# A change to a kernel

A Trainium2 kernel in raw Bass. Each change is traced through the code before it is run; then its result is given, and at the end why.

## The inputs

From the reference program:

~~~python
D_MODEL = 1024
BATCH = 1
SEQ = 512
DEPTH = 1
HEAD_DIM = 64
NSA_HEADS = D_MODEL // (2 * HEAD_DIM)
NSA_KV_GROUPS = max(1, NSA_HEADS // 4)
NSA_HPG = NSA_HEADS // NSA_KV_GROUPS
NSA_CMP_LEN = 32
NSA_CMP_STRIDE = 16
NSA_CMP_HID = 128
NSA_SEL_BLOCK = 64
NSA_SEL_TOP = 16
NSA_WINDOW = 512
NSA_Q_CHUNK = 64
MOBA_HEADS = D_MODEL // (2 * HEAD_DIM)
MOBA_BLOCK = 256
MOBA_TOP = 3
MOBA_Q_CHUNK = 32
N_EXPERTS = 32
TOP_K = 4
D_FF = 1024
SWIGLU_LIMIT = 7.0
SWIGLU_ALPHA = 1.702
MOE_BLOCK = 128
EPS = 1e-6
NEG = -1e30
FORCE_SCORE = 1e4
NSA_W = NSA_HEADS * HEAD_DIM
NSA_KV_W = NSA_KV_GROUPS * HEAD_DIM
MOBA_W = MOBA_HEADS * HEAD_DIM
MIX_W = NSA_W + MOBA_W
IN_WIDTHS = (NSA_W, NSA_KV_W, NSA_KV_W, NSA_KV_W, NSA_KV_W, NSA_KV_W, NSA_KV_W,
             3 * NSA_HEADS, MOBA_W, MOBA_W, MOBA_W)
IN_W = sum(IN_WIDTHS)
_gather_blocks = jax.vmap(jax.vmap(lambda blocks, idx: blocks[idx]))
CONV_C = 1024
CONV_W = 31
FOX_HEADS = 16
FOX_HD = 64
Q_BLOCK = 128
def setup_inputs(seed=0):
    out = dict(first_inputs(seed))
    for name, value in second_inputs(seed + 1).items():
        if name != "x":
            out[name + "_2"] = value
    return out
def setup_inputs(seed=0):
    import zlib
    import numpy as np
    out = dict(_drawn_inputs(seed))
    spreads = {}
    factors = {'ln1_g': 7.255,
     'ln2_g': 2.974,
     'nsa_q_gain': 8.0,
     'nsa_k_gain': 8.0,
     'moba_q_gain': 8.0,
     'moba_k_gain': 8.0,
     'router_b': 3.07,
     'exp_b1': 7.301,
     'exp_b2': 34.404,
     'norm1_g_2': 3.031,
     'conv_ln_g_2': 19.917,
     'conv_ln_b_2': 21.136,
     'normf_g_2': 8.233,
     'conv_b_2': 8.0,
     'norm2_g_2': 7.295}
    for name, (base, spread) in spreads.items():
        noise = np.random.default_rng([zlib.crc32(name.encode()), seed]).standard_normal(out[name].shape)
        drawn = base * np.exp(spread * noise) if base else spread * noise
        out[name] = jnp.asarray(drawn.astype(out[name].dtype))
    for name, factor in factors.items():
        out[name] = (out[name] * factor).astype(out[name].dtype)
    return out
~~~

## The kernel

This version passes the check below. Parts that the changes do not touch are left out, as marked.

~~~python
import math
from contextlib import ExitStack
import concourse.bass as bass
from concourse import mybir
F32 = mybir.dt.float32
F32R = mybir.dt.float32r
BF16 = mybir.dt.bfloat16
U32 = mybir.dt.uint32
I32 = mybir.dt.int32
ALU = mybir.AluOpType
ACT = mybir.ActivationFunctionType
AX = mybir.AxisListType.X
P = 128
D = 1024
S = 512
# ... lines 16 to 21 left out
W = 512
SLOTS = 4
# ... lines 24 to 29 left out
N_EXP, TOP_K, FF = 32, 4, 1024
MAX_BLOCKS = (S * TOP_K + N_EXP * (P - 1)) // P
CONV_W = 31
FOX_HEADS = 16
PEER_HEADS, PEER_TOPK, PEER_KEYS = 8, 16, 128
# ... lines 35 to 65 left out
    at, cols = 0, []
# ... lines 67 to 74 left out
        self.eng, self.sem, self.n, self.base = eng, sem, 0, 0
# ... lines 76 to 90 left out
class Env:
    def __init__(self, nc, ctx, d):
# ... lines 93 to 95 left out
        self.ring = ctx.enter_context(nc.sbuf_tensor("ring", [P, 2 * SLOTS, 2048], F32))
# ... lines 97 to 102 left out
        self.used = self.used_dve = 0
    def const(self, name, rows=P):
        at, n = CONST_COLS[name]
        return self.consts[0:rows, at:at + n]
    def slot(self, i):
# ... lines 108 to 117 left out
        own, sem = (self.of_dve, self.a_used) if by_dve else (self.of_pe, self.w_used)
# ... lines 119 to 129 left out
def stage(nc, name, held=()):
    ctx = ExitStack()
    sb = lambda n, shape, dt=F32: ctx.enter_context(nc.sbuf_tensor(f"{name}_{n}", shape, dt))
    ps = lambda n, shape, dt=F32: ctx.enter_context(nc.psum_tensor(f"{name}_{n}", shape, dt))
    sems = list(held)
    def sem(n):
        sems.append(nc.alloc_semaphore(f"{name}_{n}"))
        return sems[-1]
# ... lines 138 to 144 left out
class Pieces:
    def __init__(self, env, name, ctx):
        nc, at = env.nc, env.ring_at
        self.env = env
# ... lines 149 to 151 left out
        self.landed = [nc.alloc_semaphore(f"{name}_landed{i}") for i in range(RAW)]
        self.hi_done, self.lo_done, self.used, self.summed = (nc.alloc_semaphore(f"{name}_{n}") for n in ("hi_done", "lo_done", "used", "summed"))
# ... lines 154 to 170 left out
        own, sem = (self.of_dve, self.summed) if by_dve else (self.of_pe, self.used)
# ... lines 172 to 178 left out
    def round(self, act):
# ... lines 180 to 186 left out
        self.env.nc.scalar.activation(self.hi[:, m % RAW, 0:n], self.raw[:, i % RAW, 0:n], ACT.Copy).then_inc(self.hi_done, 1)
    def split(self, dve):
# ... lines 189 to 192 left out
        dve.wait_ge(self.hi_done, m + 1)
        self.env.nc.vector.tensor_tensor(self.lo[:, i % RAW, 0:n], self.raw[:, i % RAW, 0:n], self.hi[:, m % RAW, 0:n].bitcast(F32), ALU.subtract
                                         ).then_inc(self.lo_done, 1)
    def round_part(self, act, q):
# ... lines 197 to 199 left out
        if q == 0:
            act.wait_ge(self.landed[i % RAW], 16 * (i // RAW + 1))
            act.wait_ge(self.used, self.rounds - RAW + 1)
        ins = self.env.nc.scalar.activation(self.hi[:, self.rounds % RAW, cut], self.raw[:, i % RAW, cut], ACT.Copy)
        if q == 3:
            ins.then_inc(self.hi_done, 1)
            self.rounds += 1
    def split_part(self, dve, q):
# ... lines 208 to 211 left out
        if q == 0:
            dve.wait_ge(self.hi_done, m + 1)
        ins = self.env.nc.vector.tensor_tensor(self.lo[:, i % RAW, cut], self.raw[:, i % RAW, cut], self.hi[:, m % RAW, cut].bitcast(F32), ALU.subtract)
        if q == 3:
            ins.then_inc(self.lo_done, 1)
            self.splits += 1
    def take(self, pe):
# ... lines 219 to 221 left out
        pe.wait_ge(self.lo_done, m + 1)
# ... lines 223 to 235 left out
class Tiles:
    def __init__(self, nc, pieces, acc, done):
        self.nc, self.pieces, self.acc, self.done, self.ends = nc, pieces, acc, done, []
    def half(self, pe, ht, half, freed=None, n_freed=0, after=None, order=range(NT), before={}, arrived=None):
        w = self.pieces.take(pe)
        cols = w[0].shape[2]
        for t in order:
# ... lines 243 to 252 left out
            if t == NT - 1:
                last.then_inc(self.pieces.used, 1)
# ... lines 255 to 263 left out
    def ready(self, eng, j, t):
        if t < NT - 1:
            eng.wait_ge(self.done, (NT - 1) * j + t + 1)
        else:
            eng.wait_ge(self.pieces.used, self.ends[j])
# ... lines 269 to 283 left out
def first_norm(env, mod, c_act, ht, z, pieces):
    nc, d = env.nc, env.d
    ctx, sb, ps, sem = stage(nc, "ada")
    ON_DVE, ON_PE = ((0, 1, 2), (4, 5, 6)), ((3,), (7,))
    B_SCALE, G_AT = KC, 2 * KC
    with ctx:
# ... lines 290 to 299 left out
        (c_landed, x_landed, b_landed, gb_landed, const_landed, cleared, cond, eps_set, own_ok, squared, root, recip, normed_act, normed_dve, gb_turn, turn, moved,
         cols_ok, exact_ok, hi_ok, lo_ok, act_chain, chain_s) = (sem(n) for n in (
# ... lines 302 to 328 left out
        def _(act):
# ... lines 330 to 340 left out
            for t in range(2):
                nc.scalar.activation(normed(t), env.x[:, t, :], ACT.Copy, scale=rstd[:, t:t + 1]).then_inc(normed_act, 1)
            for n in range(2 * NT):
                q, t = n // NT, n % NT
                act.wait_ge(turn, n + 1)
                nc.scalar.activation(x_t[:, 4 * q:4 * q + 4, t * P:(t + 1) * P], turned[:, t, :].rearrange("p (k c) -> p k c", k=4), ACT.Copy).then_inc(moved, 1)
# ... lines 347 to 356 left out
        def _(dve):
            chain = Chain(dve, chain_s)
            def sum_rows(n, half):
# ... lines 360 to 366 left out
                if half:
                    dve.sem_inc(own_ok, 1)
            def col_of(n):
# ... lines 370 to 377 left out
                else:
                    dve.sem_inc(cols_ok, 1)
            def scaled(k):
                q = k // 4
                nc.vector.tensor_scalar(exact(k), x_t[:, k, :], cols[:, 2 * q, k % 4:k % 4 + 1], cols[:, 2 * q + 1, k % 4:k % 4 + 1], ALU.mult, ALU.add
                                        ).then_inc(exact_ok, 1)
            def rest(k):
                dve.wait_ge(hi_ok, k + 1)
                dve.wait_ge(exact_ok, k + 1)
# ... lines 387 to 467 left out
def project_and_compress(env, mod, c_act, ht, z, kct, vc, gs, pieces):
    nc, d = env.nc, env.d
    ctx, sb, ps, sem = stage(nc, "in1")
    PAIRS = CMP_LEN // 2
    with ctx:
# ... lines 473 to 621 left out
        def _(dve):
# ... lines 623 to 636 left out
            def square_sums(j):
                for i in of_tile(j):
# ... lines 639 to 644 left out
                    dve.sem_inc(summed, 1)
# ... lines 646 to 655 left out
            def keys():
# ... lines 657 to 663 left out
                dve.sem_inc(k_sums, 1)
            def scale_keys():
# ... lines 666 to 670 left out
                dve.sem_inc(normed, 1)
# ... lines 672 to 681 left out
            dve.sem_inc(paired, 1)
# ... lines 683 to 725 left out
def attention(env, name, zs, heads, fill=None, loads=None, act_between=None, dve_between=None):
    nc = env.nc
    ctx, sb, ps, sem = stage(nc, name)
    zq, zk, zv = zs
    UNITS, STEPS = 2 * NT, 2 * NT * len(heads)
    with ctx:
# ... lines 732 to 783 left out
        def _(pe):
# ... lines 785 to 805 left out
            def value(g):
# ... lines 807 to 859 left out
        def _(act):
            def operand_out(i, m):
# ... lines 862 to 864 left out
                nc.scalar.activation(dst, turn_bank(i, m)[0:AUG, :], ACT.Copy).then_inc(tq_moved, 1)
            for m in range(len(heads[0].operands)):
                operand_out(0, m)
            for g in range(STEPS):
# ... lines 869 to 880 left out
                if n == 7 and heads[i].cmp:
                    act.wait_ge(tq_turn, turn_of(i) + 1)
                    nc.scalar.activation(ct[0:N_CMP, :], tq[0:N_CMP, :], ACT.Copy).then_inc(tq_moved, 1)
        @block.vector
        def _(dve):
# ... lines 886 to 897 left out
            def finish(i, n):
# ... lines 899 to 902 left out
                if not head.cmp:
                    if n == 2:
                        chain(nc.vector.tensor_tensor(result(i, 0), own[:, 0], bc(r[:, 0]), ALU.mult))
                    if n == 3:
                        chain(nc.vector.tensor_tensor(result(i, 1), own[:, 1], bc(r[:, 1]), ALU.mult))
                        dve.sem_inc(o_free, 1)
                    return
                if n == 1:
# ... lines 911 to 916 left out
                    dve.sem_inc(c_free, 1)
# ... lines 918 to 921 left out
                if n == 3:
                    chain(nc.vector.tensor_tensor(o1[:], o1[:], o2[:], ALU.add))
                    chain(nc.vector.tensor_tensor(o2[:], own[:, 1], bc(wgt[:, 2]), ALU.mult))
                    dve.sem_inc(o_free, 1)
# ... lines 926 to 980 left out
def first_mixer(env, mod, y_dram, blocks):
    nc = env.nc
    step = nc.alloc_semaphore("late_step")
    with nc.sbuf_tensor("gs", [P, NT, 24], F32) as gs, nc.sbuf_tensor("kct", [P, GROUPS, N_CMP], F32) as kct, \
            nc.sbuf_tensor("c_act", [P, KC], F32) as c_act, nc.sbuf_tensor("vc", [P, GROUPS, HD], F32) as vc:
        z_at = -(-nc.sbuf_base // 32) * 32
        with ExitStack() as C, nc.sbuf_tensor("z1", [P, NT, IN1], F32) as z:
# ... lines 988 to 990 left out
            with nc.sbuf_tensor("spare1", [P, 8192], F32) as env.spare:
                ht_lo = nc.alloc_sbuf_tensor_at("ht1_lo", [P, KC, S], F32R, offset=at + 4096 * 4)
                with nc.sbuf_tensor("ht1", [P, KC, S], F32R) as ht_hi:
# ... lines 994 to 1000 left out
MAX_OVER = MAX_BLOCKS - N_EXP
# ... lines 1002 to 1012 left out
def load_chunk(env, sp, e, kind, n, slot, landed):
    sp.dma_start(env.ring[:, slot, :].rearrange("p (a n) -> p a n", a=2),
                 expert_rows(env.d, e, kind, n).rearrange("(a p) n -> p a n", p=P)).then_inc(landed[slot], 16)
def output_and_route(env, z, zr, chunk_cols, ht_lo, pieces, mod, m, scratch_at):
    nc, d = env.nc, env.d
    ctx, sb, ps, sem = stage(nc, "out1")
# ... lines 1019 to 1021 left out
    with ctx:
# ... lines 1023 to 1102 left out
        def _(pe):
# ... lines 1104 to 1106 left out
            def chunk(t, j, kk):
                last = product(nc, acc[:, t % 2 * 2 + j, :], (hi(t, kk), lo(t, kk)), tuple(a[:, kk % 4, :] for a in weights[2 * j + kk // 4]),
                               kk == 0, kk == KC - 1)
                if kk == KC - 1:
                    last.then_inc(done, 1)
# ... lines 1112 to 1213 left out
        def _(act):
# ... lines 1215 to 1217 left out
            def cast_bias(rows):
                nc.scalar.activation(m["parts"][0:rows], biases[0:rows], ACT.Copy).then_inc(cast, 1)
            for n in range(KC):
                act.wait_ge(turn, n + 1)
                nc.scalar.activation(zr[:, :, H1 + n * P:H1 + (n + 1) * P], tp2[:, n % 2, :].rearrange("p (t c) -> p t c", t=NT), ACT.Copy).then_inc(hi_ok, 1)
# ... lines 1223 to 1247 left out
            for n in range(4):
                act.wait_ge(m["landed"][n], 16)
                nc.scalar.activation(first_hi[:, n, :], env.ring[:, n, :], ACT.Copy).then_inc(m["hi_done"], 1)
            for q in range(2):
                act.wait_ge(x_turn, q + 1)
                nc.scalar.activation(xt_hi[:, 4 * q:4 * q + 4, :], tp2[:, q, :].rearrange("p (k c) -> p k c", k=4), ACT.Copy).then_inc(x_hi, 1)
        @block.vector
        def _(dve):
            chain = Chain(dve, chain_s)
            ALL = [P, N, N_EXP]
            def pick(t):
                dve.wait_ge(logits, t + 1)
                chain(nc.vector.tensor_tensor(lg[:], lps, rb[:], ALU.add))
                dve.sem_inc(lg_read, 1)
# ... lines 1262 to 1289 left out
            for t in range(NT):
# ... lines 1291 to 1297 left out
                dve.sem_inc(acc_free, 1)
# ... lines 1299 to 1338 left out
            dve.sem_inc(first_ok, 1)
# ... lines 1340 to 1382 left out
            dve.sem_inc(celled, 1)
# ... lines 1384 to 1401 left out
def expert_blocks(env, slots, expert_at, over_expert, n_over, row_pick, parts, h_dram, y_dram, landed, rows_at, col_ready, gathered, hi_done, lo_done, w_hi, w_lo, bend, first_x_lo, first_xt):
    nc, d = env.nc, env.d
    ctx, sb, ps, sem = stage(nc, "moe")
    SL = 8
    with ctx:
# ... lines 1407 to 1409 left out
        xt = [first_xt, [sb("xt_hi_b", [P, KC, P], F32R), sb("xt_lo_b", [P, KC, P], F32R)]]
# ... lines 1411 to 1414 left out
        lin = sb("lin", [P, FF])
        hidt = [sb("hidt_hi", [P, KC, P], F32R), sb("hidt_lo", [P, KC, P], F32R)]
        part_at.append(place_at())
        y = sb("y", [P, D]); pick = [sb(f"pick_{u}", [P, P], BF16) for u in "ab"]
        assert rows_at + HI_AT == -(-nc.sbuf_base // 32) * 32
        sb("hi_room", [P, SL, 2048])
        g_part, l_part, y_part = (nc.alloc_sbuf_tensor_at(f"moe_{n}_part", [P, FF], F32R, offset=at) for n, at in zip("gly", part_at))
        glu_ps = ps("glu_ps", [P, 2, W]); lin_ps = ps("lin_ps", [P, 2, W]); yp = ps("yp", [P, 2, W]); tp = ps("tp", [P, 2, W])
        (used, x_turn, x_hi, x_lo, g_done, l_done, glu_done, sig_done, lin_done, hid_done,
         h_turn, h_hi, h_lo, pick_ready, y_moved, stored, tick) = (sem(n) for n in (
            "used", "x_turn", "x_hi", "x_lo", "g_done", "l_done", "glu_done", "sig_done",
# ... lines 1426 to 1432 stand in the diff
        to_first = sb("to_first", [P, P], F32R)
        flat = lambda bank, rows=P: bank[0:rows].rearrange("p q n -> p (q n)")
        order = [("g", n) for n in range(4)] + [("y", n) for n in range(4)] + [("l", n) for n in range(4)]
        ending = order[0:4] + order[8:12] + order[4:8]
        at = lambda i, j: 8 + 12 * i + j
        slot_of = lambda par, j: (12 * par + j) % SL
        @block.sync
        def _(sp):
            def expert(b):
                return sp.value_load(expert_at[0:1, span(b, 1)], min_val=0, max_val=N_EXP - 1)
            def stream(i, par, kinds):
                e_now, e_next = expert(i), expert(i + 1)
                for j, (kind, n) in enumerate(kinds):
                    sp.wait_ge(used, 12 * i + j + 1)
                    load_chunk(env, sp, e_next if kind != "y" else e_now, kind, n, slot_of(par, j), landed)
# ... lines 1448 to 1454 left out
            for n in range(4):
                sp.wait_ge(used, 12 * (N_EXP - 1) + n + 1)
                load_chunk(env, sp, e_last, "y", n, slot_of(1, n), landed)
            sp.wait_ge(tables, 1)
            n = sp.value_load(n_over[0:1, 0:1], min_val=0, max_val=1)
            with sp.If(n > 0):
                with sp.Fori(0, MAX_OVER) as o:
                    e = sp.value_load(over_expert[0:1, bass.ds(o, 1)], min_val=0, max_val=N_EXP - 1)
                    for j in range(12):
                        sp.wait_ge(used, MAIN_CHUNKS + o * 12 + max(j - SL + 1, 0))
                        load_chunk(env, sp, e, "gly"[j // 4], j % 4, j % SL, landed)
            sp.sem_inc(tick, 1)
        @block.gpsimd
        def _(pool):
            def gather(i, rows=P):
                nc.gpsimd.tensor_copy(col[:], slots[:, span(i, 1)]).then_inc(col_ready, 1)
                pool.wait_ge(col_ready, i + 1)
                pool.sem_inc(tick, 1)
                nc.gpsimd.indirect_dma_start(xg[0:rows], None, h_dram, bass.IndirectOffsetOnAxis(col[0:rows, 0:1], 0)).then_inc(gathered, 16)
            def next_rows(b, rows):
                pool.wait_ge(gathered, b * 16)
                pool.sem_inc(tick, 1)
                pool.wait_ge(x_turn, b * 2)
                pool.sem_inc(tick, 1)
                gather(b, rows)
            pool.sem_inc(x_turn, 2)
            pool.wait_ge(x_turn, 2)
            pool.sem_inc(col_ready, 1)
# ... lines 1483 to 1490 left out
            with pool.If(n > 0):
                with pool.Fori(0, MAX_OVER) as o:
                    pool.wait_ge(gathered, o * 16 + N_EXP * 16)
                    pool.sem_inc(tick, 1)
                    pool.wait_ge(x_turn, o * 2 + N_EXP * 2)
                    pool.sem_inc(tick, 1)
                    gather(o + N_EXP)
            pool.sem_inc(tick, 1)
        @block.tensor
        def _(pe):
# ... lines 1501 to 1506 left out
            def turn_few_rows(b):
                pe.wait_ge(gathered, b * 16 + 16)
                pe.sem_inc(tick, 1)
# ... lines 1510 to 1512 left out
            def turn_hidden(b):
                pe.wait_ge(hid_done, b + 1)
                for q in range(2):
                    for j in range(4):
                        last = nc.tensor.transpose(tp[:, q, j * P:(j + 1) * P], lin[:, (4 * q + j) * P:(4 * q + j + 1) * P], ident)
                    last.then_inc(h_turn, 1)
            def turn_few_hidden(b):
                pe.wait_ge(hid_done, b + 1)
                pe.sem_inc(tick, 1)
                for k in range(KC):
                    last = nc.tensor.transpose(tp[:, 0, k * HALF:(k + 1) * HALF], lin[0:HALF, k * P:(k + 1) * P], ident[0:HALF, 0:HALF])
                last.then_inc(h_turn, 2)
            def few_chunk(s, slot, n, both, bank):
                pe.wait_ge(lo_done, s + 1)
                for a in range(2):
                    k = 2 * n + a
                    for w in (w_hi, w_lo):
                        for q in range(2):
                            last = nc.tensor.matmul(bank[:, q, :], both[:, k, :], w[:, slot, a * D + q * W:a * D + (q + 1) * W],
                                                    start=k == 0 and w is w_hi, stop=k == KC - 1 and w is w_lo)
                last.then_inc(used, 1)
            def add_part(part, bank):
                for q in range(2):
                    last = nc.tensor.matmul(bank[:, q, :], to_first[:], part[:, q * W:(q + 1) * W], start=False, stop=True, skip_group_check=True)
                return last
            def chunk(s, slot, n, lhs, bank):
                pe.wait_ge(lo_done, s + 1)
                for a in range(2):
                    k = 2 * n + a
                    for l, w in ((0, w_hi), (0, w_lo), (1, w_hi)):
                        for q in range(2):
# ... lines 1544 to 1549 stand in the diff
                return last
            def to_small(i, n_small, first=False):
                b = i + 1
                pe.wait_ge(x_lo, b * 2 + 2)
                pe.wait_ge(glu_done, b)
                for j in range(4):
                    few_chunk(at(i, j), slot_of(0, j), j, xt[1][0], glu_ps)
                    if j == 1:
                        if not first:
                            pe.wait_ge(y_parted, n_small)
# ... lines 1560 to 1564 left out
                for j in range(4):
                    chunk(at(i, 4 + j), slot_of(0, 4 + j), j, hidt, yp)
                    if j == 0:
                        turn_rows(b + 1)
                    if j == 1:
                        pe.wait_ge(g_parted, n_small + 1)
# ... lines 1571 to 1573 left out
                for j in range(4):
                    few_chunk(at(i, 8 + j), slot_of(0, 8 + j), j, xt[1][0], lin_ps)
            def from_small(i, n_small, few_next=True):
                b = i + 1
                pe.wait_ge(x_lo, b * 2 + 2)
                pe.wait_ge(glu_done, b)
                for j in range(4):
                    chunk(at(i, j), slot_of(1, j), j, xt[0], glu_ps)
                    if j == 1:
                        pe.wait_ge(l_parted, n_small + 1)
                        bias(lin_ps, 1, FF, True)
                        add_part(l_part, lin_ps).then_inc(l_done, 1)
                pe.wait_ge(pick_ready, b + 1)
# ... lines 1587 to 1594 stand in the diff
                bias(lin_ps, 0, FF).then_inc(l_done, 1)
                pe.wait_ge(h_lo, b * 2)
                pe.wait_ge(y_moved, b)
                for j in range(4):
                    few_chunk(at(i, 8 + j), slot_of(1, 8 + j), j, hidt[0], yp)
                    if j == 0 and not few_next:
                        turn_rows(b + 1)
            def last_step(i):
                b = i + 1
                pe.wait_ge(x_lo, b * 2 + 2)
                pe.wait_ge(glu_done, b)
                for j in range(4):
                    chunk(at(i, j), slot_of(0, j), j, xt[1], glu_ps)
# ... lines 1608 to 1614 left out
                for j in range(4):
                    chunk(at(i, 4 + j), slot_of(0, 4 + j), j, xt[1], lin_ps)
                bias(lin_ps, 1, FF).then_inc(l_done, 1)
                pe.wait_ge(h_lo, b * 2)
                pe.wait_ge(y_moved, b)
                for j in range(4):
                    chunk(at(i, 8 + j), slot_of(0, 8 + j), j, hidt, yp)
# ... lines 1622 to 1628 left out
            for w in (w_hi, w_lo):
                if w is w_lo:
                    pe.wait_ge(lo_done, 1)
# ... lines 1632 to 1635 left out
            last.then_inc(used, 1)
# ... lines 1637 to 1643 left out
            for j in range(4):
                chunk(4 + j, 4 + j, j, xt[0], lin_ps)
            bias(lin_ps, 0, FF).then_inc(l_done, 1)
# ... lines 1647 to 1654 left out
            with pe.If(n > 0):
                with pe.Fori(0, MAX_OVER) as o:
# ... lines 1657 to 1662 left out
                    for j in range(8):
                        chunk(o * 12 + MAIN_CHUNKS + j, j, j % 4, xt[0], (glu_ps, lin_ps)[j // 4])
                    bias(glu_ps, 0, 0).then_inc(g_done, 1)
                    bias(lin_ps, 0, FF).then_inc(l_done, 1)
                    turn_hidden(b)
                    pe.wait_ge(h_lo, b * 2 + 2)
                    pe.wait_ge(y_moved, b + 1)
                    for j in range(4):
                        chunk(o * 12 + MAIN_CHUNKS + 8 + j, j, j, hidt, yp)
            keep_busy(nc, env, glu_ps[:, 0, :], 4)
        @block.scalar
        def _(act):
            def round_rows(b, u):
                for q in range(2):
                    act.wait_ge(x_turn, b * 2 + q + 1)
                    nc.scalar.activation(xt[u][0][:, 4 * q:4 * q + 4, :], tp[:, q, :].rearrange("p (k c) -> p k c", k=4), ACT.Copy).then_inc(x_hi, 1)
            def round_few_rows(b):
                act.wait_ge(x_turn, b * 2 + 2)
                nc.scalar.activation(xt[1][0][:, :, 0:HALF], tp[:, 1, :].rearrange("p (k c) -> p k c", k=KC), ACT.Copy).then_inc(x_hi, 2)
            def round_few_hidden(b):
                act.wait_ge(h_turn, b * 2 + 2)
                nc.scalar.activation(hidt[0][:, :, 0:HALF], tp[:, 0, :].rearrange("p (k c) -> p k c", k=KC), ACT.Copy).then_inc(h_hi, 2)
            def round_hidden(b, dst=hidt):
                for q in range(2):
                    act.wait_ge(h_turn, b * 2 + q + 1)
                    nc.scalar.activation(dst[0][:, 4 * q:4 * q + 4, :], tp[:, q, :].rearrange("p (k c) -> p k c", k=4), ACT.Copy).then_inc(h_hi, 1)
# ... lines 1689 to 1694 stand in the diff
                nc.scalar.activation(sig[0:rows], flat(glu_ps, rows), ACT.Sigmoid, scale=1.702).then_inc(sig_done, 1)
            def glu_part(b, chunks):
                act.wait_ge(used, chunks)
                act.wait_ge(glu_done, b)
                nc.scalar.activation(g_part[:], flat(glu_ps), ACT.Copy).then_inc(g_parted, 1)
            def lin_part(b, chunks):
                act.wait_ge(used, chunks)
                act.wait_ge(h_turn, b * 2)
                nc.scalar.activation(l_part[:], flat(lin_ps), ACT.Copy).then_inc(l_parted, 1)
            def rows_part(b, chunks):
                act.wait_ge(used, chunks)
                act.wait_ge(stored, b * 16 + 16)
                nc.scalar.activation(y_part[:], flat(yp), ACT.Copy).then_inc(y_parted, 1)
            def few_rows_out(b, n_small):
                act.wait_ge(y_done, n_small + 1)
                nc.scalar.activation(y[0:HALF], flat(yp, HALF), ACT.Copy).then_inc(y_moved, 1)
                act.wait_ge(y_moved, b + 2)
                act.dma_start(y_dram[span(b * P, HALF), :], y[0:HALF]).then_inc(stored, 16)
            def rows_out(b, chunks):
                act.wait_ge(used, chunks)
                act.wait_ge(stored, b * 16 + 16)
                nc.scalar.activation(y[:], yp[:].rearrange("p q n -> p (q n)"), ACT.Copy).then_inc(y_moved, 1)
                act.wait_ge(y_moved, b + 2)
                act.dma_start(y_dram[span(b * P, P), :], y[:]).then_inc(stored, 16)
            def to_small(i, eights, n_small, first=False):
                b = i + 1
                for j in range(12):
                    round_chunk(slot_of(0, j), (eights + (8 + j) // SL + 1) * 16)
                    if j == 2 and not first:
                        rows_part(i - 1, at(i, 0))
                    if j == 4:
                        round_hidden(i)
                        if not first:
                            few_rows_out(i - 1, n_small - 1)
                    if j == 6:
# ... lines 1730 to 1742 stand in the diff
                        round_few_hidden(i)
                        gate_of(b)
                    if j == 9 and few_next:
                        round_few_rows(b + 1)
                if not few_next:
                    round_rows(b + 1, 1)
            def last_step(i):
                b = i + 1
                for j in range(12):
                    round_chunk(slot_of(0, j), (at(i, j) // SL + 1) * 16)
# ... lines 1753 to 1759 left out
                for j in range(4):
                    round_chunk(slot_of(1, j), (at(b, j) // SL + 1) * 16)
                    if j == 1:
                        round_hidden(b, xt[0])
                rows_out(i, at(i, 12))
                rows_out(b, at(b, 4))
            act.sem_inc(y_moved, 1)
            act.sem_inc(stored, 16)
            act.sem_inc(x_hi, 2)
            nc.scalar.activation(to_first[:], env.consts[:, at_ident + HALF:at_ident + HALF + P], ACT.Copy).then_inc(shifter, 1)
            for j in range(4, 7):
                round_chunk(j, 16)
# ... lines 1772 to 1783 left out
            with act.If(n > 0):
                with act.Fori(0, MAX_OVER) as o:
                    b = o + N_EXP
                    round_rows(b, 0)
                    for j in range(8):
                        round_chunk(j, o * (32 if j < 4 else 16) + (main + 1) * 16)
                    gate_of(b)
                    for j in range(4):
                        round_chunk(j, o * 32 + (main + 2) * 16)
                    round_hidden(b)
                    rows_out(b, o * 12 + MAIN_CHUNKS + 12)
            act.wait_ge(stored, n * (16 * MAX_OVER) + (N_EXP + 1) * 16)
            act.sem_inc(tick, 1)
        @block.vector
        def _(dve):
# ... lines 1799 to 1801 left out
            def rest_of_few_rows(b):
                dve.wait_ge(x_hi, b * 2 + 2)
                nc.vector.tensor_tensor(xt[1][0][:, :, HALF:P], tp[:, 1, :].rearrange("p (k c) -> p k c", k=KC), xt[1][0][:, :, 0:HALF].bitcast(F32), ALU.subtract).then_inc(x_lo, 2)
            def rest_of_few_hidden(b):
                dve.wait_ge(h_hi, b * 2 + 2)
                nc.vector.tensor_tensor(hidt[0][:, :, HALF:P], tp[:, 0, :].rearrange("p (k c) -> p k c", k=KC), hidt[0][:, :, 0:HALF].bitcast(F32), ALU.subtract).then_inc(h_lo, 2)
            def rest_of_rows(b, u):
                for q in range(2):
                    dve.wait_ge(x_hi, b * 2 + q + 1)
                    cut = slice(4 * q, 4 * q + 4)
                    nc.vector.tensor_tensor(xt[u][1][:, cut, :], tp[:, q, :].rearrange("p (k c) -> p k c", k=4), xt[u][0][:, cut, :].bitcast(F32), ALU.subtract).then_inc(x_lo, 1)
            def rest_of_hidden(b, dst=hidt):
                for q in range(2):
                    dve.wait_ge(h_hi, b * 2 + q + 1)
                    cut = slice(4 * q, 4 * q + 4)
                    nc.vector.tensor_tensor(dst[1][:, cut, :], tp[:, q, :].rearrange("p (k c) -> p k c", k=4), dst[0][:, cut, :].bitcast(F32), ALU.subtract).then_inc(h_lo, 1)
# ... lines 1818 to 1823 stand in the diff
            def hidden(b, rows=P):
                dve.wait_ge(l_done, b + 1)
                nc.vector.tensor_scalar(lin[0:rows], flat(lin_ps, rows), GLU_MAX + 1.0, 1.0 - GLU_MAX, ALU.min, ALU.max).then_inc(lin_done, 1)
                dve.wait_ge(lin_done, b + 1)
                dve.wait_ge(glu_done, b + 1)
                nc.vector.scalar_tensor_tensor(lin[0:rows], glu[0:rows], GATED_MAX, lin[0:rows], ALU.min, ALU.mult).then_inc(hid_done, 1)
            def to_small(i, first=False):
                b = i + 1
                pick_row(b, 1, HALF)
                for j in range(12):
                    rest_of_chunk(at(i, j), slot_of(0, j))
                    if j == 0 and first:
                        hidden(i)
                    if j == 4:
                        rest_of_hidden(i)
                    if j == 8:
                        rest_of_rows(b + 1, 0)
                    if j == 10:
                        gate_glu(b, HALF)
            def from_small(i, few_next=True):
# ... lines 1844 to 1850 stand in the diff
                        rest_of_few_hidden(i)
                    if j == 8:
                        gate_glu(b)
                    if j == 9 and few_next:
                        rest_of_few_rows(b + 1)
                    if j == 11:
                        hidden(b)
                if not few_next:
                    rest_of_rows(b + 1, 1)
            def last_step(i):
                b = i + 1
                pick_row(b, 1)
                for j in range(12):
                    rest_of_chunk(at(i, j), slot_of(0, j))
# ... lines 1865 to 1870 left out
                rest_of_hidden(b, xt[0])
                for j in range(4):
                    rest_of_chunk(at(b, j), slot_of(1, j))
            chain = Chain(dve, chain_s)
            def overflow_tables():
                chain(nc.vector.tensor_tensor(early_end, bend[:].unsqueeze(1).to_broadcast([P, MAX_OVER, N_EXP]),
                                              env.const("iota")[:, 0:MAX_OVER].unsqueeze(2).to_broadcast([P, MAX_OVER, N_EXP]), ALU.is_le))
                chain(nc.vector.tensor_reduce(ebf[:], early_end, AX, ALU.add))
                chain(nc.vector.tensor_scalar(ebf[:], ebf[:], float(N_EXP - 1), None, ALU.min))
                chain.also(nc.vector.tensor_copy(over_expert[:], ebf[:]))
                chain(nc.vector.tensor_scalar(row_pick[:, N_EXP:MAX_BLOCKS], ebf[:], env.const("expert_of_row"), None, ALU.is_equal))
                chain(nc.vector.tensor_scalar(ebf[:, 0:1], bend[:, N_EXP - 1:N_EXP], 0.0, None, ALU.is_gt))
                chain(nc.vector.tensor_copy(n_over[:], ebf[:, 0:1]))
                dve.sem_inc(tables, 1)
            dve.sem_inc(x_lo, 2)
# ... lines 1886 to 1914 left out
            dve.sem_inc(tick, 1)
C2_GATE, C2_Q, C2_F, C2_GA, C2_GB = D, 2 * D, 5 * D, 5 * D + FOX_HEADS, 6 * D + FOX_HEADS
PAD = CONV_W - 1
def combine_and_norm(env, one, gate, dest, y_dram, g_row, got_rows, ht, early, pieces, gain, first_loads):
    nc = env.nc
    ON_PE = TOP_K - 1
    ctx, sb, ps, sem = stage(nc, "norm3")
    with ctx:
# ... lines 1923 to 1928 left out
        landed, b2_landed, mixed, mix_turn, mix_ok, diag_ok, summed, added, root, eps_set, ready, turn, hi_ok, lo_ok, act_s, chain_s = (sem(n) for n in (
            "landed", "b2_landed", "mixed", "mix_turn", "mix_ok", "diag_ok", "summed", "added", "root", "eps_set", "ready", "turn", "hi_ok", "lo_ok", "act_chain", "chain"))
# ... lines 1931 to 1935 left out
        bank = lambda n: turned[:, n % 4, :].rearrange("p (k c) -> p k c", k=4)
# ... lines 1937 to 1950 left out
        def _(act):
            chain = Chain(act, act_s)
            for n in range(NT * ON_PE):
                nc.scalar.activation(diag[:, n, :], env.const("ident"), ACT.Copy, scale=gate[:, n // ON_PE, n % ON_PE:n % ON_PE + 1]).then_inc(diag_ok, 1)
                if n == 2 * ON_PE - 1:
                    act.wait_ge(mix_turn, 1)
                    nc.scalar.activation(mix_t, turned[0:N_EXP, 0, :].rearrange("e (t c) -> e t c", t=NT), ACT.Copy).then_inc(mix_ok, 1)
            act.wait_ge(eps_set, 1)
            chain(nc.scalar.activation(junk[:], eps[:], ACT.Sqrt))
            for t in range(NT):
# ... lines 1961 to 1965 left out
                for n in range(2 * t, 2 * t + 2):
                    act.wait_ge(turn, n + 1)
                    nc.scalar.activation(place(ht[0], n), bank(n), ACT.Copy).then_inc(hi_ok, 1)
        @block.vector
        def _(dve):
            chain = Chain(dve, chain_s)
            def rest(t):
                for n in range(2 * t, 2 * t + 2):
                    dve.wait_ge(hi_ok, n + 1)
                    nc.vector.tensor_tensor(place(ht[1], n), bank(n), place(ht[0], n).bitcast(F32), ALU.subtract).then_inc(lo_ok, 1)
# ... lines 1976 to 2037 left out
def conv_and_qkv(env, pieces, ht, zq, zk, zv, conv, glu, sg_dram, aug_q, aug_k, later_loads):
    nc, d = env.nc, env.d
    ctx, sb, ps, sem = stage(nc, "conv")
    H = FOX_HEADS
    with ctx:
# ... lines 2043 to 2060 left out
        value = lambda p, c: (val if p % 2 == 0 else acc)[:, c, :]
# ... lines 2062 to 2077 left out
        def _(pe):
            for p in range(KC // 2):
# ... lines 2080 to 2085 left out
                last.then_inc(pieces.used, 1)
                w = pieces.take(pe)
                for c in range(2):
                    for k in range(KC):
                        last = product(nc, gate(p, c), tuple(a[:, k, c * P:(c + 1) * P] for a in w), tuple(a[:, k, :] for a in ht), k == 0, k == KC - 1)
                    last.then_inc(gate_done if c == 0 else pieces.used, 1)
# ... lines 2092 to 2121 left out
        def _(act):
# ... lines 2123 to 2137 left out
            for p in range(KC // 2):
                for c in range(2):
# ... lines 2140 to 2144 left out
                    else:
                        act.wait_ge(pieces.used, begin + 2 * p + 2)
# ... lines 2147 to 2180 left out
        def _(dve):
            chain = Chain(dve, chain_s)
            taken = [0]
            def glu_of(n):
                dve.wait_ge(sig_done, n + 1)
                nc.vector.tensor_tensor(glu[:, n, PAD:PAD + S], value(n // 2, n % 2), sig[:, n % 2, :], ALU.mult).then_inc(glu_done, 1)
# ... lines 2187 to 2211 left out
            for c in range(RAW, 26):
# ... lines 2213 to 2221 left out
                if c == 14:
# ... lines 2223 to 2226 left out
                    dve.sem_inc(mins, 1)
                if c == 16:
                    dve.wait_ge(exped, 1)
                    chain(nc.vector.tensor_scalar(ls[:], ls[:], 1.0, None, ALU.add))
                    dve.sem_inc(plus, 1)
                if c == 17:
# ... lines 2233 to 2235 left out
                    dve.sem_inc(lsd, 1)
# ... lines 2237 to 2257 left out
def second_mixer(env, m, y_dram, routed):
    nc, d = env.nc, env.d
    C = ExitStack()
    with C:
        sb = lambda n, shape, dt=F32: C.enter_context(nc.sbuf_tensor(n, shape, dt))
        pieces = Pieces(env, "mix2", None)
        at = -(-nc.sbuf_base // 32) * 32
# ... lines 2265 to 2272 left out
        got_rows, sga, env.spare = laid("got_rows", 2, [P, NT * TOP_K, D]), laid("sga", 5, [P, NT, D]), laid("spare2", 0, [P, 2 * piece])
# ... lines 2274 to 2300 left out
        self.both, self.i = both, i
# ... lines 2302 to 2306 left out
def join_and_peer(env, pieces, o, conv, conv_hi, conv_lo, sga, sg_dram, at):
    nc, d = env.nc, env.d
    ctx, sb, ps, sem = stage(nc, "last", pieces.semaphores)
    K, SL, GR = PEER_TOPK, 8, 2
# ... lines 2311 to 2315 left out
    with ctx:
# ... lines 2317 to 2349 left out
        slot = lambda n: rows[n % SL // (SL // 2)][:, n % (SL // 2), :]
        banks = ps("banks", [P, 8, W])
        acc, tp = banks[:, 0:NT, :], banks[:, NT:8, :]
# ... lines 2353 to 2357 left out
        landed, done, freed, conv_ok, cut_ok, row_turn, hi_ok, lo_ok, mixed = (sem(f"join_{n}") for n in (
            "landed", "done", "freed", "conv_ok", "cut_ok", "turn", "hi_ok", "lo_ok", "mixed"))
# ... lines 2360 to 2365 left out
        gathered = [sem(f"gathered{s}") for s in range(SL)]
# ... lines 2367 to 2375 left out
        def _(sp):
# ... lines 2377 to 2392 left out
            sp.wait_ge(pieces.used, n_pieces - 3)
            query_tile(2)
            sp.wait_ge(pieces.used, n_pieces - 1)
            query_tile(3)
            sp.wait_ge(pieces.used, n_pieces)
# ... lines 2398 to 2406 left out
        def _(pool):
            for u in range(UNITS):
                pool.wait_ge(chosen, u + 1)
                for s in range(K):
                    n = u * K + s
                    if SL // 2 <= n < SL - 1:
                        pool.wait_ge(done, out_done + (2, 5, 6)[n - SL // 2])
                    if n == SL - 1:
                        pool.wait_ge(pieces.used, n_pieces)
                    if n >= SL:
                        pool.wait_ge(v_used, n - SL + 1)
                    nc.gpsimd.indirect_dma_start(slot(n), None, d["peer_uv"],
                                                 bass.IndirectOffsetOnAxis(ids[:, u % 4, s:s + 1], 0)).then_inc(gathered[n % SL], 16)
        @block.tensor
        def _(pe):
# ... lines 2422 to 2501 left out
            mix(0, 0, 3, hind).then_inc(pieces.used, 1)
            mix(0, 1, 1, every).then_inc(done, 1)
            mix(0, 1, 2, every).then_inc(done, 1)
            mix(0, 1, 3, every).then_inc(pieces.used, 1)
# ... lines 2506 to 2512 left out
            mix(1, 0, 3, every).then_inc(pieces.used, 1)
            mix(1, 1, 3, every).then_inc(pieces.used, 1)
# ... lines 2515 to 2517 left out
            for u in range(UNITS):
# ... lines 2519 to 2521 left out
                for g in range(GROUPS_OF):
                    for s in range(g * GR, (g + 1) * GR):
# ... lines 2524 to 2529 left out
                        if final:
                            pe.wait_ge(v_used, n + 1)
                            pe.sem_inc(t_done, 1)
# ... lines 2533 to 2554 left out
        def _(act):
            chain = Chain(act, act_s)
            def rows_out(first):
                for n in range(first, first + 4):
                    act.wait_ge(row_turn, n + 1)
                    nc.scalar.activation(ht3[0].rows(n % KC), tp[:, n % 4, :].rearrange("p (t c) -> p t c", t=NT), ACT.Copy).then_inc(hi_ok, 1)
# ... lines 2561 to 2583 left out
            for k in range(KC):
                nc.scalar.activation(conv_hi[:, k, :], conv[:, k, :], ACT.Copy).then_inc(conv_ok, 1)
# ... lines 2586 to 2602 left out
            for u in range(UNITS):
                t, head = u // PEER_HEADS, u % PEER_HEADS
                for g in range(GROUPS_OF):
                    n = u * K + g * GR
                    one = 1 if u == UNITS - 1 and g == GROUPS_OF - 1 else GR
                    for n in range(n, n + GR, one):
                        act.wait_ge(dotted, n + one)
                        nc.scalar.activation(act_out[:, n % SL:n % SL + one], dot[:, n % SL:n % SL + one], ACT.Gelu_apprx_tanh).then_inc(gelu, 1)
# ... lines 2611 to 2646 left out
            act.sem_inc(last_squared, 1)
# ... lines 2648 to 2650 left out
        def _(dve):
            chain = Chain(dve, chain_s)
            def rows_lo(first):
                for n in range(first, first + 4):
                    dve.wait_ge(hi_ok, n + 1)
                    nc.vector.tensor_tensor(ht3[1].rows(n % KC), tp[:, n % 4, :].rearrange("p (t c) -> p t c", t=NT), ht3[0].rows(n % KC).bitcast(F32), ALU.subtract).then_inc(lo_ok, 1)
# ... lines 2657 to 2669 left out
            def choose(u, part):
                p = u % 2
                if part == 0:
# ... lines 2673 to 2675 left out
                    dve.sem_inc(seen, 1)
# ... lines 2677 to 2702 left out
            def take(n, t):
                dve.wait_ge(gathered[n % SL], (n // SL + 1) * 16)
                left = slot(n)[:, 0:D]
                nc.vector.tensor_tensor_reduce(left, left, h(t), 1.0, 0.0, ALU.mult, ALU.add, dot[:, n % SL:n % SL + 1]).then_inc(dotted, 1)
# ... lines 2707 to 2764 left out
            dve.wait_ge(pieces.used, n_pieces - 2)
# ... lines 2766 to 2774 left out
            dve.wait_ge(pieces.used, n_pieces)
# ... lines 2776 to 2824 left out
            dve.sem_inc(last_summed, 1)
# ... lines 2826 to 2828 left out
def build(nc, d):
    with ExitStack() as ctx:
        env = Env(nc, ctx, d)
# ... lines 2832 to 2835 left out
        moe, _, _, sem = stage(nc, "blocks")
        def blocks():
            sb = lambda n, shape, dt=F32: moe.enter_context(nc.sbuf_tensor(n, shape, dt, side="right"))
            return {"y_dram": y_dram, "h_dram": nc.dram_tensor("h_rows", (S, D), F32, kind="Internal").ap(),
# ... lines 2840 to 2844 left out
                    "hi_done": sem("hi_done"), "lo_done": sem("lo_done"),
                    "w_hi": nc.alloc_sbuf_tensor_at("moe_w_hi", [P, 2 * SLOTS, 2048], F32R, offset=rows_at + HI_AT),
                    "w_lo": nc.alloc_sbuf_tensor_at("moe_w_lo", [P, 2 * SLOTS, 2048], F32R, offset=env.ring_at),
                    "landed": [sem(f"landed{c}") for c in range(2 * SLOTS)]}
# ... lines 2849 to 2893 left out
~~~

## The check

Each version is built for the chip and then run in the instruction-level simulator with its race detector on. The run must end, and the outputs must be finite and agree with the reference within bounds. A version can fail by a data race, a semaphore race, a deadlock, NaN or inf, wrong values, a read of memory that it has not written, or a refusal by the build. The simulator fills memory that was never written with NaN and refuses most reads of bytes that still belong to an earlier tile. The race detector takes semaphore waits and drains, with what follows from them, as order. Queue order serves between TensorE's matmuls and transposes, except in the row-tile case below; on another engine it does not order a compute instruction's write after an earlier compute instruction's read, whatever the distance. It also counts as data races, when nothing orders them, two engines on one PSUM bank and 32-partition quadrant, reads included; two matmuls from different row tiles of one tiling mode into one bank and quadrant; and two Pool instructions in which different Q7 cores both read or both write the same 16 partitions, the cores being counted from each operand's start partition. A wait on an engine's compute instruction covers its earlier compute instructions. Most reads of SBUF or PSUM bytes last written under another tensor's name are refused, padding included.

## Change 1, to the kernel above

~~~diff
--- before.py
+++ after.py
@@ -1426,7 +1426,7 @@
             "lin_done", "hid_done", "h_turn", "h_hi", "h_lo", "pick_ready", "y_moved", "stored", "tick"))
         g_parted, l_parted, y_parted, y_done, blank, shifter = (sem(n) for n in ("g_parted", "l_parted", "y_parted", "y_done", "blank", "shifter"))
         tables = sem("tables"); chain_s = sem("chain")
-        early_end = lin[:, 0:MAX_OVER * N_EXP].rearrange("p (o e) -> p o e", o=MAX_OVER); ebf = sb("ebf", [P, MAX_OVER])
+        early_end = lin[:, 0:MAX_OVER * N_EXP].rearrange("p (o e) -> p o e", o=MAX_OVER); ebf = sb("ebf", [P, MAX_OVER]); x_exact = sb("x_exact", [P, 2, P]); exact_ok = sem("exact_ok")
         block = ctx.enter_context(nc.Block())
         ident = env.const("ident")
         at_ident = CONST_COLS["ident"][0]
@@ -1544,6 +1544,13 @@
                             last = nc.tensor.matmul(bank[:, q, :], lhs[l][:, k, :], w[:, slot, a * D + q * W:a * D + (q + 1) * W],
                                                     start=k == 0 and l == 0 and w is w_hi, stop=bank is yp and k == KC - 1 and l == 1)
                 last.then_inc(used, 1)
+            def exact_chunk(s, slot, n, bank):
+                pe.wait_ge(lo_done, s + 1)
+                for a in range(2):
+                    k = 2 * n + a
+                    for q in range(2):
+                        last = nc.tensor.matmul(bank[:, q, :], x_exact[:, a, :], env.ring[:, slot, a * D + q * W:a * D + (q + 1) * W], start=k == 0, stop=False)
+                last.then_inc(used, 1)
             def bias(bank, u, c0, open_again=False):
                 for q in range(2):
                     last = nc.tensor.matmul(bank[:, q, :], pick[u][0:96, :], parts[0:96, c0 + q * W:c0 + (q + 1) * W], start=False, stop=True, skip_group_check=open_again)
@@ -1587,8 +1594,12 @@
                 bias(glu_ps, 0, 0).then_inc(g_done, 1)
                 pe.wait_ge(lin_done, b)
                 for j in range(4):
-                    chunk(at(i, 4 + j), slot_of(1, 4 + j), j, xt[0], lin_ps)
+                    if j == 3:
+                        exact_chunk(at(i, 4 + j), slot_of(1, 4 + j), j, lin_ps)
+                    else:
+                        chunk(at(i, 4 + j), slot_of(1, 4 + j), j, xt[0], lin_ps)
                     if j == 0:
+                        pe.wait_ge(exact_ok, n_small + 1)
                         turn_few_hidden(i)
                     if j == 1 and few_next:
                         turn_few_rows(b + 1)
@@ -1689,6 +1700,12 @@
             def round_chunk(slot, value):
                 act.wait_ge(landed[slot], value)
                 nc.scalar.activation(w_hi[:, slot, :], env.ring[:, slot, :], ACT.Copy).then_inc(hi_done, 1)
+            def pass_chunk(s, slot, value):
+                act.wait_ge(landed[slot], value)
+                act.wait_ge(hi_done, s)
+                act.sem_inc(hi_done, 1)
+            def keep_rows():
+                nc.scalar.activation(x_exact[:], tp[:, 1, 2 * P:4 * P].rearrange("p (k c) -> p k c", k=2), ACT.Copy).then_inc(exact_ok, 1)
             def gate_of(b, rows=P):
                 act.wait_ge(g_done, b + 1)
                 act.wait_ge(glu_done, b)
@@ -1730,13 +1747,18 @@
                         glu_part(b, at(i, 4))
                     if j == 8:
                         round_rows(b + 1, 0)
+                        keep_rows()
                     if j == 9:
                         gate_of(b, HALF)
                 rows_out(i, at(i, 8))
             def from_small(i, eights, few_next=True):
                 b = i + 1
                 for j in range(12):
-                    round_chunk(slot_of(1, j), (eights + (20 + j) // SL + 1) * 16)
+                    value = (eights + (20 + j) // SL + 1) * 16
+                    if j == 7:
+                        pass_chunk(at(i, j), slot_of(1, j), value)
+                    else:
+                        round_chunk(slot_of(1, j), value)
                     if j == 2:
                         lin_part(i, at(i, 0))
                     if j == 7:
@@ -1818,6 +1840,10 @@
             def rest_of_chunk(s, slot):
                 dve.wait_ge(hi_done, s + 1)
                 nc.vector.tensor_tensor(w_lo[:, slot, :], env.ring[:, slot, :], w_hi[:, slot, :].bitcast(F32), ALU.subtract).then_inc(lo_done, 1)
+            def pass_chunk(s):
+                dve.wait_ge(hi_done, s + 1)
+                dve.wait_ge(lo_done, s)
+                dve.sem_inc(lo_done, 1)
             def gate_glu(b, rows=P):
                 dve.wait_ge(sig_done, b + 1)
                 nc.vector.scalar_tensor_tensor(glu[0:rows], flat(glu_ps, rows), GLU_MAX, sig[0:rows], ALU.min, ALU.mult).then_inc(glu_done, 1)
@@ -1844,7 +1870,10 @@
                 b = i + 1
                 pick_row(b, 0)
                 for j in range(12):
-                    rest_of_chunk(at(i, j), slot_of(1, j))
+                    if j == 7:
+                        pass_chunk(at(i, j))
+                    else:
+                        rest_of_chunk(at(i, j), slot_of(1, j))
                     if j == 3:
                         hidden(i, HALF)
                     if j == 7:
~~~

### Trace

1. The diff, hunk by hunk.
 - Hunk 1 adds SBUF tensor `x_exact` [P, 2, P] F32 (1 KiB a partition) and semaphore `exact_ok`.
 - Hunk 2 adds PE `exact_chunk`: reads `x_exact` and `env.ring[:, slot]`, writes `bank` (here `lin_ps`), increments `used`.
 - Hunk 3: in PE `from_small`, chunk j = 3 of the l group uses `exact_chunk`; `pe.wait_ge(exact_ok, n_small + 1)` stands before `turn_few_hidden(i)`.
 - Hunk 4 adds ACT `pass_chunk` (`landed`, `hi_done`) and `keep_rows` (reads `tp` bank 1, writes `x_exact`, increments `exact_ok`).
 - Hunk 5: ACT `to_small` calls `keep_rows()` after `round_rows(b + 1, 0)`; ACT `from_small` passes at j = 7.
 - Hunk 6 adds DVE `pass_chunk` (`hi_done`, `lo_done`).
 - Hunk 7: DVE `from_small` passes at j = 7.

2. Space and semaphores. `x_exact` is allocated after `hi_room`, so the assertion on `rows_at + HI_AT` precedes it and does not move. The growth is 1 KiB and the total cannot be formed from the printed lines. One more semaphore is also not countable here, since allocations are partly left out.

3. Do the operands of `exact_chunk` match the arithmetic? It is called with j = 3, so k = 6 and 7. `round_rows` maps `tp[:, 1, :]` with k = 4 blocks to `xt` columns 4 to 7. `tp[:, 1, 2 * P:4 * P]` is therefore k = 6 and 7, matching `x_exact[:, a, :]` for a = 0, 1. Both operands are F32, and each output is 512 fp32, one bank. `start=k == 0` is false for both k, so the group opened by chunk j = 0 continues. Three rounded products are replaced by one full fp32 product of the same values. The arithmetic closes.

4. Does the ring still hold the raw weights? `w_lo` is placed at `offset=env.ring_at`, so `rest_of_chunk` overwrites the ring in place under the name `moe_w_lo`. For a passed chunk nothing writes `w_lo` in that slot after `load_chunk`, which writes `env.ring` itself. `exact_chunk` reads `env.ring`, hence bytes last written under that name. The load of the slot's next chunk waits on `used`, which `exact_chunk` increments on its last matmul. With par = 1 and j = 7 the slot is 19 % 8 = 3; for i = 1 the sequence number is 8 + 12 + 7 = 27, and 27 % 8 = 3. This closes.

5. Do the passed semaphores stay in order? Take i = 1, s = 27. ACT waits `landed[3]`, then `hi_done` >= 27, meaning chunks 0 to 26 are rounded, then increments to 28. Chunk 28's activation is issued later, so it cannot supply that count. DVE waits `hi_done` >= 28, then `lo_done` >= 27, and increments to 28. PE waits `lo_done` >= 28. The DMA landing reaches PE through ACT's wait, ACT's increment, DVE's wait and DVE's increment. The explicit waits keep the sequencer increments from overtaking the engine's own. No deadlock: none of these waits needs a later chunk. The `w_hi` slot is simply left alone; its next rounding is for a later load that already followed `used`.

6. Is `x_exact` written before it is read, and not overwritten early? PE waits `exact_ok` >= n_small + 1 at j = 0, before `exact_chunk` at j = 3. For the first pair, n_small = 0 and the first `keep_rows` gives 1, if the callers count pairs as the other `n_small` waits do (`l_parted, n_small + 1`). The next `keep_rows` follows a wait on `x_turn` for rows transposed after the previous `exact_chunk` on PE, and TensorE matmuls complete in program order. This closes.

7. Are the new reads of `tp` protected from PE writes? `turn_few_hidden(i)` writes `tp[:, 0]` and `turn_few_rows` or a later `turn_rows` writes bank 1. Both come after `pe.wait_ge(exact_ok, n_small + 1)`. PE is ordered after `keep_rows`, so this side closes.

8. Who else touches `tp` bank 1 at that time? `tp` is [P, 2, W] with W = 512 fp32, so each q is one 2 KiB bank. In ACT `to_small` at j = 8, `round_rows(b + 1, 0)` reads q = 0, then q = 1, each with `.then_inc(x_hi, 1)`. Next, with no wait, `keep_rows()` reads `tp[:, 1, 2 * P:4 * P]` on all 128 partitions.
 On DVE, `to_small` at j = 8 calls `rest_of_rows(b + 1, 0)`. At q = 1 it does `dve.wait_ge(x_hi, b * 2 + q + 1)` with its argument one higher, then `tensor_tensor(..., tp[:, q, :]..., ALU.subtract).then_inc(x_lo, 1)`, reading bank 1 on all 128 partitions.
 For i = 0, the first pair, the argument is 2, so DVE's q = 1 wait is `x_hi` >= 6. The sixth increment comes from ACT's q = 1 rounding, the instruction just before `keep_rows`. Thus the DVE read is released exactly when `keep_rows` is free to run.

9. Does anything order these two reads? ACT to DVE: `keep_rows` increments only `exact_ok`, waited on by PE alone. Before `rest_of_rows`, DVE has waited `hi_done` for chunk j = 8, issued before `round_rows`, and `x_hi`, fired before `keep_rows`. None covers `keep_rows`. DVE to ACT: `keep_rows` would need a wait on `x_lo` or something after it; none is between the q = 1 rounding and `keep_rows`. PE's `exact_ok` wait comes later and joins neither reader to the other. The two are unordered.

10. Does a read against a read matter? The Trainium skill's PSUM page says that ScalarE and VectorE on one bank and one 32-partition quadrant collide even when both only read, and that readers then mostly get wrong data. The check counts this as a data race, reads included. The original pair was separated: ACT reading bank 1 overlapped at most DVE reading bank 0, and DVE's bank 1 read waited for ACT's bank 1 read. The added third read breaks that separation.

11. Would a different fault come first? The arithmetic, names and semaphore counts closed. The left-out lines could bear on space only. The unordered pair occurs in the first `to_small`, ahead of the first `exact_chunk`.

12. Weighing: the one fault found is the ACT read in `keep_rows` against DVE's `rest_of_rows` read of `tp` bank 1. No ordering exists on any schedule, and it recurs at each such step. The forecast is a data race reported as a PSUM bank conflict, with a build refusal for space as a small remaining possibility.

Verdict before the run: it fails with a data race (chance of passing: 4 in 100).

### Result

The version failed with a data race.

~~~text
PsumBankConflict: PSUM bank conflict (core 0): DVE READ(moe_tp) and the earlier Activation READ(moe_tp) both use PSUM bank 7, partitions 0-31, and nothing orders them: the earlier instruction is Activation instruction #288 and engine DVE is only synchronized with Activation instructions through #287.
Prior Instruction I-7271 : ACT Activation out=[dt.float32@moe_x_exact_set:[[256, 128], [1, 256]]] in=[dt.float32@moe_tp_set+768:[[1024, 128], [1, 256]], 0, 1, 0] func=ActivationFunctionType.Copy  update:S[moe_exact_ok]++1
Current Instruction I-7733 : DVE TensorTensor wait:S[moe_x_hi]>=6 out=[dt.float32r@moe_xt_lo_a_1715_set+512:[[1024, 128], [1, 512]]] in=[dt.float32@moe_tp_set+512:[[1024, 128], [1, 512]], dt.float32@moe_xt_hi_a_1714_set+512:[[1024, 128], [1, 512]]] op=AluOpType.subtract  update:S[moe_x_lo]++1
~~~

## Trying a fix

Step 9 found this: ACT #288 is `keep_rows`, issued after the rounding that gives `moe_x_hi` its sixth increment, so DVE's wait covers ACT only through #287. `keep_rows` must come before that increment, with its own wait for the second transpose.

~~~diff
--- before.py
+++ after.py
@@ -1705,5 +1705,6 @@
                 act.wait_ge(hi_done, s)
                 act.sem_inc(hi_done, 1)
-            def keep_rows():
+            def keep_rows(b):
+                act.wait_ge(x_turn, b * 2 + 2)
                 nc.scalar.activation(x_exact[:], tp[:, 1, 2 * P:4 * P].rearrange("p (k c) -> p k c", k=2), ACT.Copy).then_inc(exact_ok, 1)
             def gate_of(b, rows=P):
@@ -1747,6 +1748,6 @@
                         glu_part(b, at(i, 4))
                     if j == 8:
+                        keep_rows(b + 1)
                         round_rows(b + 1, 0)
-                        keep_rows()
                     if j == 9:
                         gate_of(b, HALF)
~~~

With `keep_rows` first, DVE's wait for `x_hi` at 6 counts a later ACT instruction and covers the copy as well. The earlier wait asks `x_turn` for 6, which both transposes of the same rows supply, so no cycle arises. No space or semaphore is added. The remaining risk is a fault hidden until now in the passed chunk: its sequencer increments, its reads of `env.ring`, or the mixed fp32 group in `lin_ps`. Chance of passing: 84 in 100.

The patched version passed the check.

The pass shows that, with this pair ordered, the check finds no other fault. The patch cures it: `keep_rows` now precedes both roundings, so `x_hi` at 6 covers it; the patched version was not run on a chip. All of the change stays. The order is slightly wider than needed: the q = 0 rounding now also waits for `x_turn` at `b * 2 + 2`, giving up its possible overlap with the second half's transposes.

## Why change 1 failed

The deciding rule stands in the check and in the Trainium skill's PSUM page: ScalarE and VectorE may not use one bank and quadrant at once, two reads included. That page measured wrong data and status 1004 when such reads overlap. Before the change, the q = 1 rounding was ACT's last read of that bank before DVE's turn, and the `x_hi` wait kept them apart. DVE is released just as `keep_rows` can start, so a chip would likely be harmed; not run.

The trace in hindsight. The forecast was right. Steps 8 and 9 decided it, and both hold. Step 6 rested partly on left-out callers for how `n_small` counts, and step 2 left space and the semaphore count open. Step 11 therefore claims too much where it says that the left-out lines could bear on space only. The patched version keeps `x_exact`, `exact_ok`, both `pass_chunk` functions and `exact_chunk`, so its pass settles those doubts for the check, along with the ring reads of step 4 and the counts of step 5.

To carry over. When a change adds a PSUM access on one engine, check that something orders it against every other engine's access to the same bank and quadrant, even if both only read. Standing before the increment that releases the other engine, where that increment is on a compute instruction of the same engine, is one way; a wait on the other engine's finished access is another.
